# A change to a kernel

A Trainium2 kernel in Tile. Each change is traced through the code before it is run; then its result is given, and at the end why.

## The inputs

From the reference program:

~~~python
D_MODEL = 1024
BATCH = 1
SEQ = 256
DEPTH = 2
MEM_LEN = 256
HEAD_DIM = 64
N_SB_HEADS = 8
N_FOX_HEADS = 8
N_MEM_HEADS = 4
MEM_HEAD_DIM = 128
SB_W = N_SB_HEADS * HEAD_DIM
FOX_W = N_FOX_HEADS * HEAD_DIM
MEM_W = N_MEM_HEADS * MEM_HEAD_DIM
N_BRANCH = 3
IN_W = 3 * SB_W + 3 * FOX_W + N_FOX_HEADS + MEM_W
D_FF = ((8 * D_MODEL // 3 + 127) // 128) * 128
Q_BLOCK = 128
RMS_EPS = 1e-6
N_A_LAYERS = DEPTH // 2
N_B_LAYERS = DEPTH - N_A_LAYERS
CONV_WIDTH = 3
D_FF_2 = 2816
N_HEADS = 8
QK_NOPE_DIM = 128
QK_ROPE_DIM = 64
V_HEAD_DIM = 128
Q_LORA_RANK = 512
KV_LORA_RANK = 256
ROPE_THETA = 10000.0
_drawn_inputs = setup_inputs
def setup_inputs(seed=0):
    out = dict(first_inputs(seed))
    for name, value in second_inputs(seed + 1).items():
        if name != "x":
            out[name + "_2"] = value
    return out
def setup_inputs(seed=0):
    import zlib
    import numpy as np
    out = dict(_drawn_inputs(seed))
    spreads = {}
    factors = {'mem_norm_g': 4.584,
     'b_gate': 5.597,
     'a_mix_norm_2': 3.342,
     'b_mix_norm_2': 8.0,
     'b_q_norm_2': 8.0,
     'kv_in_norm_2': 8.0,
     'kv_norm_2': 8.0,
     'ffn_norm_2': 5.321,
     'final_norm_2': 2.793}
    for name, (base, spread) in spreads.items():
        noise = np.random.default_rng([zlib.crc32(name.encode()), seed]).standard_normal(out[name].shape)
        drawn = base * np.exp(spread * noise) if base else spread * noise
        out[name] = __import__('jax').numpy.asarray(drawn.astype(out[name].dtype))
    for name, factor in factors.items():
        out[name] = (out[name] * factor).astype(out[name].dtype)
    return out
~~~

## The kernel

This version passes the check below. Parts that the changes do not touch are left out, as marked.

~~~python
import math
from contextlib import ExitStack
import numpy as np
import concourse.bass as bass
import concourse.tile as tile
from concourse import mybir
F32 = mybir.dt.float32
F32R = mybir.dt.float32r
AF = mybir.ActivationFunctionType
ALU = mybir.AluOpType
AX = mybir.AxisListType
PSUM = bass.MemoryType.PSUM
DRAM = bass.MemoryType.DRAM
P = 128
D = 1024
S = 256
NT = 2
KD = D // P
DFF = 2816
KF = DFF // P
DEPTH = 2
EPS = 1e-6
NEG = -1.0e30
def _by_k(w):
    return w.reshape(w.shape[0] // P, P, w.shape[1])
def _by_col(w):
    k, n = w.shape[0] // P, w.shape[1] // P
    return w.reshape(k, P, n, P).transpose(2, 1, 0, 3).reshape(n, P, k * P)
def _side_by_side(parts):
    return _by_k(np.concatenate(parts, axis=1))
def _woven(parts):
    return np.stack([_by_col(p) for p in parts], axis=1).reshape(-1, P, parts[0].shape[0])
def _pairs(a):
    n, p, w = a.shape
    return a.reshape(n // 2, 2, p, w).transpose(0, 2, 1, 3).reshape(n // 2, p, 2 * w)
def _head_cols(w, first, width, stride, n):
    return w.reshape(w.shape[0], n, stride)[:, :, first:first + width].reshape(w.shape[0], n * width)
def _halves(w):
    return w.reshape(-1, 2, 4, 64).transpose(0, 2, 1, 3).reshape(w.shape)
def _w_in(I, l):
    w = I["w_in"][l]
    o = np.cumsum([0, 512, 512, 512, 512, 512, 512, 8, 512])
    p = {n: w[:, o[i]:o[i + 1]] for i, n in enumerate(["qs", "ks", "vs", "qf", "kf", "vf", "f", "qm"])}
    return {n: _halves(a) if n in ("qs", "ks", "qf", "kf") else a for n, a in p.items()}
def _br(I, l, name):
    return _pairs(_by_col(I[name][l]))
def _pad_cols(w, n):
    out = np.zeros((w.shape[0], n), w.dtype)
    out[:, :w.shape[1]] = w
    return out
def _three(w):
    a = _by_k(w)
    a = np.concatenate([a, np.zeros((1,) + a.shape[1:], a.dtype)])
    return a.reshape(3, 3, P, -1).transpose(0, 2, 1, 3).reshape(3, P, -1)
def _gains(I):
    rows = []
    for l in range(DEPTH):
        rows += [I["ffn1_pre_g"][l], I["ffn1_post_g"][l], I["mix_pre_g"][l], I["mix_post_g"][l],
                 I["ffn2_pre_g"][l], I["ffn2_post_g"][l]]
    rows += [I["mem_norm_g"], I["a_mix_norm_2"][0], I["ffn_norm_2"][0], I["kv_in_norm_2"],
             I["b_mix_norm_2"][0], I["ffn_norm_2"][1], I["final_norm_2"]]
    rows.append(np.concatenate([I["b_q_norm_2"][0], I["kv_norm_2"], np.zeros(256, np.float32)]))
    return np.stack(rows)
GAIN = {n: i for i, n in enumerate(
    [f"{n}{l}" for l in range(DEPTH) for n in ("ffn1_pre", "ffn1_post", "mix_pre", "mix_post", "ffn2_pre", "ffn2_post")]
    + ["mem", "a_mix", "ffnA", "kv_in", "b_mix", "ffnB", "final", "small"])}
def _per_partition(I):
    cols = []
    for l in range(DEPTH):
        cols.append(I["b_gate"][l].reshape(24, P).T)
    cols.append(I["a_conv_2"][0].reshape(3, 8, P).transpose(2, 1, 0).reshape(P, 24))
    for l in range(DEPTH):
        cols.append(I["ffn_conv_2"][l].reshape(3, 44, P).transpose(2, 1, 0).reshape(P, 132))
    bf = np.zeros((P, DEPTH), np.float32)
    bf[:8] = I["b_forget"].T
    cols.append(bf)
    return np.ascontiguousarray(np.concatenate(cols, axis=1))
PP_BGATE, PP_ACONV, PP_FCONV, PP_BF, PP_N = 0, 48, 72, 336, 338
def _consts():
    i = np.arange(P)
    after = (i[:, None] > i[None, :])
    strict = (i[:, None] < i[None, :])
    cmask = np.where(i[None, :] <= i[:, None], 0.0, NEG)
    inv = (1.0 / (np.float32(10000.0) ** (np.arange(0, 64, 2, dtype=np.float32) / np.float32(64)))).astype(np.float32)
    ang = np.arange(S, dtype=np.float32)[:, None] * inv[None, :]
    cos, sin = np.cos(ang).astype(np.float32), np.sin(ang).astype(np.float32)
    tok = lambda a: a.reshape(NT, P, 32).transpose(1, 0, 2).reshape(P, 64)
    ones = np.ones((P, P))
    return np.concatenate([after, ones, strict, cmask, tok(cos), tok(sin)], axis=1).astype(np.float32)
C_AFTER, C_ONES, C_STRICT, C_CMASK, C_COS, C_SIN, C_N = 0, 128, 256, 384, 512, 576, 640
class Act:
    def __init__(self, prog, nk):
        n = -(-nk // 4)
        self.hi = [prog.t4(F32R, "acth") for _ in range(n)]
        self.lo = [prog.t4(F32R, "actl") for _ in range(n)]
    def h(self, k, ts=slice(0, S)):
        return self.hi[k // 4][:, k % 4, ts]
    def l(self, k, ts=slice(0, S)):
        return self.lo[k // 4][:, k % 4, ts]
    def part(self, k, n, t):
        ts = slice(t * P, t * P + P)
        return [x[k // 4][:, k % 4:k % 4 + n, ts] for x in (self.hi, self.lo)]
    def blocks(self, k, n):
        return [x[k // 4][:, k % 4:k % 4 + n] for x in (self.hi, self.lo)]
class Task:
    def __init__(self, gen, due):
        self.gen, self.due, self.alive = gen, due, True
class Program:
    NW = 8
    NB4 = 18
    NB2 = 13
    NR = 5
    NG = 3
    FINE = 3
    DELAY = dict(h1=500, across=5000, first=4000, pT=3000, sb_half=16000, sb_z=3500, sb_ln=4500, sb_cum=2000, sb_w=3000,
                 sb_o=2600, decay=8000, fox_gap=4000, att_o=1000, fox_p=7000, mem_gap=4000, mem_p=6500, mem_norm=20000,
                 conv0=3000, conv_gap=3000, cf_gap=3000, kv=6000, q=4000, rope=4500, lat_gap=3500, lat_o=500,
                 lat_p=5000, n_conv=4000, n_ffnA=4000, n_q=4000, n_mla=4000, n_ffn1=11000, n_mix=6500, n_ffn2=6500)
    TAIL = 6
    HEAD = 6
    HEAD0 = 2
    WARM = 4
    def __init__(self, nc, tc, ctx, stop=None):
        self.nc, self.tc, self.stop = nc, tc, stop
        self.sources = {}
        pool = lambda name, **kw: ctx.enter_context(tc.tile_pool(name=name, bufs=1, **kw))
        self.cp, self.wp, self.ap_, self.sp = pool("const"), pool("w"), pool("act"), pool("work")
        self.pm, self.pz, self.pt = [pool(n, space=PSUM) for n in ("pmm", "pz", "ptr")]
        self.dp = pool("dram", space=DRAM)
        self.now, self.tasks, self.inside = 0.0, [], False
    def spawn(self, gen, delay=0):
        t = Task(gen, self.now + delay)
        self.tasks.append(t)
        self.pump()
        return t
    def step(self, t):
        self.inside = True
        try:
            t.due = max(self.now, t.due) + next(t.gen)
        except StopIteration:
            t.alive = False
            self.tasks.remove(t)
        self.inside = False
    def pump(self):
        while not self.inside:
            due = [t for t in self.tasks if t.due <= self.now]
            if not due:
                return
            self.step(min(due, key=lambda t: t.due))
    def tick(self, ns):
        self.now += ns
        self.pump()
    def join(self, *tasks):
        assert not self.inside
        for t in tasks:
            while t is not None and t.alive:
                n = min(self.tasks, key=lambda t: t.due)
                self.now = max(self.now, n.due)
                self.step(n)
    def following(self, task, gen):
        yield from self.wait(task)
        yield from gen
    def wait(self, *tasks):
        while any(t.alive for t in tasks):
            yield 400
    def t4(self, dt=F32, name="t4", shape=(4, S)):
        return self.ap_.tile([P] + list(shape), dt, tag="t4", bufs=self.NB4, name=name)
    def t2(self, dt=F32, name="t2", shape=(512,)):
        return self.sp.tile([P] + list(shape), dt, tag="t2", bufs=self.NB2, name=name)
    def col(self, n, name):
        return self.sp.tile([P, n], F32, tag="col", bufs=16, name=name)
    def mm_bank(self, name="mm"):
        return self.pm.tile([P, 512], F32, tag="mm", bufs=4, name=name)
    def z_bank(self):
        return self.pz.tile([P, 512], F32, tag="z", bufs=2, name="z")
    def tr_bank(self):
        return self.pt.tile([P, 512], F32, tag="tr", bufs=2, name="tr")
    def dram(self, name, shape, fn):
        self.sources[name] = fn
        return self.nc.dram_tensor(name, tuple(shape), F32, kind="ExternalInput").ap()
    def weights(self, name, n, w, fn):
        return self.dram(name, (n, P, w), fn)
    def take(self, src, i, parts=1):
        nc, w = self.nc, src.shape[2]
        raw = self.wp.tile([P, 1024], F32, tag="raw", bufs=self.NR, name="raw")
        hi = self.wp.tile([P, 1024], F32R, tag="hi", bufs=self.NW, name="hi")
        lo = self.wp.tile([P, 1024], F32R, tag="lo", bufs=self.NW, name="lo")
        for a in range(0, w, w // parts):
            cs = slice(a, a + w // parts)
            nc.sync.dma_start(out=raw[:, cs], in_=src[i][:, cs])
            self.last_hi = nc.scalar.copy(out=hi[:, cs], in_=raw[:, cs])
            nc.vector.tensor_tensor(out=lo[:, cs], in0=raw[:, cs], in1=hi[:, cs].bitcast(F32), op=ALU.subtract)
        return hi, lo
    def gain(self, name, half=False):
        g = self.sp.tile([P, D], F32, tag="gain", bufs=self.NG, name="gain")
        self.nc.sync.dma_start(out=g, in_=self.gains[GAIN[name]].partition_broadcast(P))
        if half:
            self.nc.gpsimd.tensor_scalar(out=g, in0=g, scalar1=0.5, scalar2=1.0, op0=ALU.mult, op1=ALU.mult)
        return g
    def mm_a(self, outs, x, k, t, hi, lo, first, last):
        nc = self.nc
        ts = slice(t * P, t * P + P)
        for ps, cs in outs:
            nc.tensor.matmul(ps, x.h(k, ts), hi[:, cs], start=first, stop=False)
            nc.tensor.matmul(ps, x.h(k, ts), lo[:, cs], start=False, stop=False)
        for ps, cs in outs:
            nc.tensor.matmul(ps, x.l(k, ts), hi[:, cs], start=False, stop=last)
        self.tick(sum(3 * ps.shape[1] / 2.4 for ps, _ in outs))
    def mm_b(self, ps, x, hi, lo, nk, base=0):
        nc = self.nc
        for k in range(nk):
            c = slice(base + k * P, base + k * P + P)
            nc.tensor.matmul(ps, hi[:, c], x.h(k), start=k == 0, stop=False)
            nc.tensor.matmul(ps, hi[:, c], x.l(k), start=False, stop=False)
            nc.tensor.matmul(ps, lo[:, c], x.h(k), start=False, stop=k == nk - 1)
            self.tick(3 * S / 2.4)
    def cols_b(self, src, blocks, x, nk, per, evac):
        ps = chunk = None
        for b in blocks:
            if b % per == 0:
                chunk = self.take(src, b // per)
            if b % 2 == 0:
                ps = self.mm_bank().rearrange("p (a q) -> p a q", q=S)
            self.mm_b(ps[:, b % 2], x, *chunk, nk, base=(b % per) * nk * P)
            if b % 2:
                evac(b - 1, ps)
    def rows_a(self, chunks, outs, x, done, head=0, tail=0, ready=(None, None)):
        nk = len(chunks)
        held = []
        ready = list(ready)
        def run(t, part):
            self.join(ready[t])
            for k, c in part:
                self.mm_a(outs[t], x, k, t, *c, first=k == 0, last=k == nk - 1)
        for k in range(nk):
            held.append((k, chunks[k]()))
            if k < head:
                run(0, held[-1:])
# ... lines 239 to 251 left out
        for t in range(NT):
            self.join(ready[t])
            run(t, held[:-self.FINE])
            for o in outs[t]:
                for k, c in held[-self.FINE:]:
                    self.mm_a([o], x, k, t, *c, first=k == 0, last=k == nk - 1)
            done(t)
    def whole(self, src, nk, per=1, parts=1):
        kept = {}
        def one(k):
            if k % per == 0:
                kept[0] = self.take(src, k // per, parts if k == 0 else 1)
            w = src.shape[2] // per
            return [c[:, (k % per) * w:(k % per) * w + w] for c in kept[0]]
        return [lambda k=k: one(k) for k in range(nk)]
    def banks(self, n, w=512):
        ps = [[self.mm_bank(f"acc{t}{a}")[:, :w] for a in range(n)] for t in range(NT)]
        return ps, [[(p, slice(w * a, w * a + w)) for a, p in enumerate(ps[t])] for t in range(NT)]
    def split(self, dst, src, lo_engine=None):
        self.nc.scalar.copy(out=dst[0], in_=src)
        (lo_engine or self.nc.vector).tensor_tensor(out=dst[1], in0=src, in1=dst[0].bitcast(F32), op=ALU.subtract)
    def transposed(self, *parts):
        ps, w = self.tr_bank(), 0
        for n in parts:
            for c in range(n.shape[1] // P):
                self.nc.tensor.transpose(ps[:, w * P:w * P + P], n[:, c * P:c * P + P], self.ident)
                w += 1
        self.tick(w * 107)
        return ps[:, :w * P].rearrange("p (c q) -> p c q", q=P)
    def transpose_split(self, n, dst):
        self.split(dst, self.transposed(n))
    def rstd(self, sums):
        nc = self.nc
        v, r = self.col(1, "v"), self.col(1, "r")
        if len(sums) == 2:
            nc.vector.tensor_scalar(out=v, in0=sums[0], scalar1=sums[1], scalar2=EPS, op0=ALU.add, op1=ALU.add)
        else:
            nc.vector.tensor_scalar(out=v, in0=sums[0], scalar1=EPS, scalar2=None, op0=ALU.add)
        nc.gpsimd.tensor_tensor(out=r, in0=v, in1=self.mhalf, op=ALU.pow)
        return r
    def mean_sq(self, src, scale):
        junk = self.sp.tile([P, 512], F32, tag="junk", bufs=1, name="junk")
        ss = self.col(1, "ss")
        self.nc.scalar.activation(out=junk[:, :src.shape[1]], in_=src, func=AF.Square, scale=scale, accum_out=ss)
        return ss
    def row_rstd(self, h):
        return self.rstd([self.mean_sq(h[:, a * 512:a * 512 + 512], 1.0 / math.sqrt(D)) for a in range(2)])
    def nrm(self, w=512):
        return self.sp.tile([P, 512], F32, tag="nrm", bufs=3, name="nrm")[:, :w]
    def scaled(self, src, r, g):
        n = self.nrm(src.shape[1])
        self.nc.vector.scalar_tensor_tensor(out=n, in0=src, scalar=r, in1=g, op0=ALU.mult, op1=ALU.mult)
        return n
    def pre_gain(self, t, g, x, r, delay):
        h = self.h[t]
        ns = []
        for a in range(2):
            cs = slice(a * 512, a * 512 + 512)
            ns.append(self.nrm())
            self.nc.vector.tensor_tensor(out=ns[a], in0=h[:, cs], in1=g[:, cs], op=ALU.mult)
        yield delay
        for a in range(2):
            self.transpose_split(ns[a], x.part(4 * a, 4, t))
        if r is not None:
            self.nc.gpsimd.tensor_copy(out=r[:, t:t + 1], in_=self.row_rstd(h))
    def pre_norm(self, t, g, x, delay, h=None):
        h = self.h[t] if h is None else h
        r = self.row_rstd(h)
        ns = [self.scaled(h[:, a * 512:a * 512 + 512], r, g[:, a * 512:a * 512 + 512]) for a in range(2)]
        yield delay
        for a in range(2):
            self.transpose_split(ns[a], x.part(4 * a, 4, t))
    def residual(self, t, ps, post):
        nc, h = self.nc, self.h[t]
        if post is not None:
            r = self.rstd([self.mean_sq(p, 1.0 / math.sqrt(D)) for p in ps])
        for a in range(2):
            cs = slice(a * 512, a * 512 + 512)
            if post is None:
                nc.vector.tensor_tensor(out=h[:, cs], in0=ps[a], in1=h[:, cs], op=ALU.add)
                continue
            y = self.sp.tile([P, 512], F32, tag="y", bufs=2, name="y")
            nc.vector.scalar_tensor_tensor(out=y, in0=ps[a], scalar=r, in1=post[:, cs], op0=ALU.mult, op1=ALU.mult)
            nc.vector.tensor_tensor(out=h[:, cs], in0=h[:, cs], in1=y, op=ALU.add)
    def row_scales(self):
        return self.sp.tile([P, NT], F32, tag="rows", bufs=2, name="rows")
    def across(self, r, ready):
        rb = self.sp.tile([P, S], F32, tag="rb", bufs=1, name="rb")
        def make():
            nc = self.nc
            yield from self.wait(*ready)
            ds = []
            for t in range(NT):
                d = self.sp.tile([P, P], F32, tag="diag", bufs=2, name="diag")
                nc.vector.tensor_scalar(out=d, in0=self.ident, scalar1=r[:, t:t + 1], scalar2=None, op0=ALU.mult)
                ds.append(d)
            yield self.DELAY["across"]
            ps = self.tr_bank()
            for t in range(NT):
                nc.tensor.matmul(ps[:, t * P:t * P + P], self.ones32, ds[t], start=True, stop=True)
            nc.vector.tensor_copy(out=rb, in_=ps[:, :S])
        return rb, self.spawn(make())
    def both(self, rb):
        return rb.unsqueeze(1).broadcast_to((P, 2, S))
    def out_proj(self, src, nk, x, post, nxt, tail=None, before={}):
        ps, outs = self.banks(2)
        tasks = []
        tail = self.TAIL if tail is None else tail
        def then(t):
            self.residual(t, ps[t], post)
            yield from nxt(t)
        chunks = self.whole(src, nk)
        def chunk(k):
            self.join(*before.get(k, ()))
            return chunks[k]()
        self.rows_a([lambda k=k: chunk(k) for k in range(nk)], outs, x, lambda t: tasks.append(self.spawn(then(t))), tail=tail)
        return tasks
    def ffn(self, name, gw, uw, dw, l, x, r, ready, mid, nxt, early=None):
        nc = self.nc
        head = self.weights(f"{name}_gu0", KD, 1024, lambda I: _side_by_side([I[gw][l][:, :512], I[uw][l][:, :512]]))
        src = self.weights(f"{name}_gu", 36, 1024, lambda I: _woven([I[gw][l][:, 512:], I[uw][l][:, 512:]]))
        dsrc = self.weights(f"{name}_dn", KF, D, lambda I: _by_k(I[dw][l]))
        hT = Act(self, KF)
        ps, outs = self.banks(2)
        def first(t):
            sg, a = self.t2(name="sg"), self.t2(name="ga")
            nc.scalar.activation(out=sg, in_=ps[t][0], func=AF.Silu, scale=r[:, t:t + 1])
            nc.vector.scalar_tensor_tensor(out=a, in0=ps[t][1], scalar=r[:, t:t + 1], in1=sg, op0=ALU.mult, op1=ALU.mult)
            yield self.DELAY["first"]
            self.transpose_split(a, hT.part(0, 4, t))
        rb, made = self.across(r, ready)
        self.rows_a(self.whole(head, KD, parts=2 if early else 1), outs, x, lambda t: self.spawn(first(t)), head=early or self.HEAD, ready=ready)
        rb = self.both(rb)
        self.join(made)
        for c in range(4, KF):
            bank = self.mm_bank("gu").rearrange("p (a q) -> p a q", q=S)
# ... lines 388 to 394 left out
        return self.out_proj(dsrc, KF, hT, mid(), nxt)
    def softmax(self, z, nh, nk, scale):
        nc = self.nc
        m, sums = self.col(nh, "m"), self.col(nh, "sums")
        p = self.t2(name="p", shape=(nh, nk))
        nc.vector.tensor_reduce(out=m, in_=z, axis=AX.X, op=ALU.max, negate=True)
        if scale != 1.0:
            nc.vector.tensor_scalar(out=m, in0=m, scalar1=scale, scalar2=None, op0=ALU.mult)
        for i in range(nh):
            self.last_exp = nc.scalar.activation(out=p[:, i], in_=z[:, i], func=AF.Exp, bias=m[:, i:i + 1], scale=scale,
                                                 accum_out=sums[:, i:i + 1])
        return p, sums
    def weighted(self, p, sums, nh, nk, v, d, o):
        nc = self.nc
        pT = self.t2(name="pT", shape=(nh, nk // P, P))
        nc.scalar.copy(out=pT.rearrange("p h a q -> p (h a) q"), in_=self.transposed(p.rearrange("p h k -> p (h k)")))
        yield self.DELAY["pT"]
        ps = self.tr_bank()
        for i in range(nh):
            for a in range(nk // P):
                nc.tensor.matmul(ps[:, i * d:i * d + d], pT[:, i, a], v(a, i), start=a == 0, stop=a == nk // P - 1)
        self.tick(nh * (nk // P) * 4 * d / 2.4)
        r = self.col(nh, "rinv")
# ... lines 418 to 420 left out
    def keep_before(self, x, engine):
        x = x.rearrange("p (j q) -> p j q", q=P)
        engine.tensor_tensor(out=x, in0=x, in1=self.strict.unsqueeze(1).broadcast_to((P, 4, P)), op=ALU.mult)
    def stick_breaking(self, q, k, v, x):
        tasks = []
        for e in range(2):
            tasks.append(self.spawn(self.stick_breaking_half(e, q, k, v, x)))
            yield self.DELAY["sb_half"]
        yield from self.wait(*tasks)
    def stick_breaking_half(self, e, q, k, v, x):
        nc = self.nc
        rows = slice(64 * e, 64 * e + 64)
        units = []
        for a, b in ((1, 1), (0, 1), (0, 0)):
            z = self.z_bank()
            for j in range(4):
                nc.tensor.matmul(z[:, j * P:j * P + P], k[rows, j, a * P:a * P + P], q[rows, j, b * P:b * P + P],
                                 start=True, stop=True)
            self.tick(860)
            lb, ln = self.t2(name="lb"), self.t2(name="ln")
            nc.scalar.activation(out=lb, in_=z, func=AF.Abs)
            nc.scalar.activation(out=lb, in_=lb, func=AF.Exp, scale=-1.0)
            nc.scalar.activation(out=lb, in_=lb, func=AF.Ln, bias=1.0)
            nc.vector.scalar_tensor_tensor(out=lb, in0=z, scalar=0.0, in1=lb, op0=ALU.min, op1=ALU.subtract)
# ... lines 445 to 448 left out
            self.split(hl, ln, nc.gpsimd)
            units.append((a, b, lb, hl))
            yield self.DELAY["sb_z"]
        yield self.DELAY["sb_ln"]
        w, keep = {}, None
        for a, b, lb, hl in units:
            cum = self.tr_bank()
            nc.tensor.matmul(cum, self.after, hl[0], start=True, stop=False)
            nc.tensor.matmul(cum, self.after, hl[1], start=False, stop=a == b)
            if a < b:
                nc.tensor.matmul(cum, self.ones, keep[0], start=False, stop=False)
                nc.tensor.matmul(cum, self.ones, keep[1], start=False, stop=True)
            self.tick(430 if a == b else 860)
            keep = hl
            nc.vector.tensor_tensor(out=lb, in0=cum, in1=lb, op=ALU.add)
# ... lines 464 to 466 left out
            w[a, b] = lb
            yield self.DELAY["sb_cum"]
        yield self.DELAY["sb_w"]
        o = []
        for b in range(NT):
            ps = self.tr_bank()
            for j in range(4):
                for a in range(b + 1):
                    nc.tensor.matmul(ps[:, j * 64:j * 64 + 64], w[a, b][:, j * P:j * P + P], v[:, a, (4 * e + j) * 64:(4 * e + j) * 64 + 64],
                                     start=a == 0, stop=a == b)
            self.tick(4 * (b + 1) * 107)
            o.append(self.t2(name="o")[:, :S])
            nc.vector.tensor_copy(out=o[b], in_=ps[:, :S])
        yield self.DELAY["sb_o"]
        for b in range(NT):
            self.transpose_split(o[b], x.part(2 * e, 2, b))
    def decay(self, f, bias, got):
# ... lines 484 to 486 left out
        nc.scalar.activation(out=sp, in_=f, func=AF.Abs, bias=b8)
        nc.scalar.activation(out=sp, in_=sp, func=AF.Exp, scale=-1.0)
        nc.scalar.activation(out=sp, in_=sp, func=AF.Ln, bias=1.0)
        nc.vector.tensor_scalar(out=m, in0=f, scalar1=b8, scalar2=0.0, op0=ALU.add, op1=ALU.min)
        nc.vector.tensor_tensor_scan(out=c, data0=m, data1=sp, initial=0.0, op0=ALU.add, op1=ALU.subtract)
        cd = self.dp.tile([8, S], F32, tag="cd", bufs=2, name="cd")
# ... lines 493 to 497 left out
        cq = self.sp.tile([P, NT, 8], F32, tag="cq", bufs=1, name="cq")
        tr = self.tr_bank()
        for t in range(NT):
            nc.tensor.transpose(tr[:, t * 8:t * 8 + 8], c[:, t * P:t * P + P], self.ident[:8, :8])
        nc.vector.tensor_copy(out=cq, in_=tr[:, :16].rearrange("p (t h) -> p t h", h=8))
        c0 = self.t4(name="c0", shape=(8, P))
# ... lines 504 to 508 left out
    def forgetting(self, q, k, v, decay, x, before):
        yield from self.wait(*before)
        o = [self.t2(name="o", shape=(8, 64)) for _ in range(NT)]
        for t in range(NT):
            nh = 4 // (t + 1)
            tasks = []
            for e in range(2):
                for j0 in range(0, 4, nh):
                    tasks.append(self.spawn(self.forgetting_unit(t, e, j0, nh, q, k, v, decay, o[t])))
                    yield self.DELAY["fox_gap"]
            yield from self.wait(*tasks)
            yield self.DELAY["att_o"]
            self.transpose_split(o[t].rearrange("p h d -> p (h d)"), x.part(0, 4, t))
    def forgetting_unit(self, t, e, j0, nh, q, k, v, decay, o):
        nc = self.nc
        cq, ck, c0 = decay
        n = (t + 1) * P
        rows = slice(64 * e, 64 * e + 64)
        z = self.z_bank().rearrange("p (h k) -> p h k", k=n)
        for i in range(nh):
            nc.tensor.matmul(z[:, i], q[rows, j0 + i, t * P:t * P + P], k[rows, j0 + i, :n], start=True, stop=True)
        self.tick(860)
        h0 = 4 * e + j0
        for i in range(nh):
            h = h0 + i
            key = c0[:, h] if t == 0 else ck[h // 4][:, h % 4]
            nc.vector.scalar_tensor_tensor(out=z[:, i], in0=z[:, i], scalar=cq[:, t, h:h + 1], in1=key,
                                           op0=ALU.add, op1=ALU.subtract)
# ... lines 537 to 539 left out
    def memory_attention(self, q, k, v, x, before):
        yield from self.wait(*before)
        o = [self.t2(name="o", shape=(4, P)) for _ in range(NT)]
        for t in range(NT):
            tasks = []
            for h0 in range(0, 4, 2):
                tasks.append(self.spawn(self.memory_unit(t, h0, q, k, v, o[t])))
                yield self.DELAY["mem_gap"]
            yield from self.wait(*tasks)
            yield self.DELAY["att_o"]
            self.transpose_split(o[t].rearrange("p h d -> p (h d)"), x.part(0, 4, t))
    def memory_unit(self, t, h0, q, k, v, o):
        nc = self.nc
        z = self.z_bank().rearrange("p (h k) -> p h k", k=S)
        for i in range(2):
            nc.tensor.matmul(z[:, i], q[:, h0 + i, t * P:t * P + P], k[:, h0 + i], start=True, stop=True)
        self.tick(860)
        p, sums = self.softmax(z, 2, S, P ** -0.5)
        yield self.DELAY["mem_p"]
        yield from self.weighted(p, sums, 2, S, lambda a, i: v[:, a, (h0 + i) * P:(h0 + i) * P + P], P, o[:, h0:h0 + 2])
    def to_sbuf(self, dst, scale=None):
        def evac(b, ps):
            if scale is None:
                self.nc.vector.tensor_copy(out=dst[:, b:b + 2], in_=ps)
            else:
                self.nc.scalar.mul(out=dst[:, b:b + 2], in_=ps, mul=scale)
        return evac
    def memory_norm(self):
        x, g = Act(self, KD), self.gain("mem")
        def one(t):
            m = self.t4(name="memrow", shape=(D,))
            self.nc.sync.dma_start(out=m, in_=self.mem[t * P:t * P + P, :])
            yield from self.pre_norm(t, g, x, self.DELAY["mem_norm"], h=m)
        return x, [self.spawn(one(t)) for t in range(NT)]
    def memory_kv(self, l, x, ready):
        nc = self.nc
        ksrc = self.weights(f"mem_k{l}", 4, 1024, lambda I: _by_col(I["w_mem_kv"][l][:, :512]))
        vsrc = self.weights(f"mem_v{l}", 4, 1024, lambda I: _pairs(_by_k(I["w_mem_kv"][l][:, 512:])))
        k = self.t4(name="mem_k")
        v = self.t4(name="mem_v", shape=(NT, 512))
        self.join(*ready)
        self.cols_b(ksrc, range(4), x, KD, 1, self.to_sbuf(k))
        ps, outs = self.banks(1)
        self.rows_a(self.whole(vsrc, KD, 2), outs, x, lambda t: nc.scalar.copy(out=v[:, t], in_=ps[t][0]))
        return k, v
    def mixer(self, l, x, ready, mem, post, nxt):
# ... lines 586 to 594 left out
        ps, outs = self.banks(2)
        def done(t):
            nc.scalar.copy(out=vs[:, t], in_=ps[t][0])
            nc.vector.tensor_copy(out=vf[:, t], in_=ps[t][1])
        self.rows_a(self.whole(src_v, KD), outs, x, done, ready=ready, tail=2)
        def proj(n, scale=None):
            dst = self.t4(name=n)
            self.cols_b(part(n), range(4), x, KD, 1, self.to_sbuf(dst, scale))
            return dst
# ... lines 604 to 610 left out
        tasks = [self.spawn(self.stick_breaking(qs, ks, vs, o[0]))]
# ... lines 612 to 616 left out
        def bias(b, ps):
            for i in range(2):
                j = b + i
                c = PP_BGATE + 24 * l + j
                nc.vector.tensor_scalar(out=gates[j // 4][:, j % 4], in0=ps[:, i], scalar1=self.pp[:, c:c + 1], scalar2=None, op0=ALU.add)
# ... lines 622 to 642 left out
    def conv3(self, y, ps, col):
        nc = self.nc
        w = [self.pp[:, col + i:col + i + 1] for i in range(3)]
        nc.scalar.mul(out=y, in_=ps, mul=w[2])
        for i in (1, 2):
            nc.vector.scalar_tensor_tensor(out=y[:, i:], in0=ps[:, :S - i], scalar=w[2 - i], in1=y[:, i:], op0=ALU.mult, op1=ALU.add)
    def conv_mixer(self, x, r, ready, nxt):
# ... lines 650 to 655 left out
        ps = [[self.mm_bank("ca"), self.mm_bank("cb")[:, :S]] for _ in range(NT)]
        outs = [[(p[0], slice(0, 512)), (p[1], slice(512, 768))] for p in ps]
        rows = []
        def first(t):
            cc, p, b = [self.t2(name=n)[:, :S] for n in ("cc", "cp", "cb")]
            nc.scalar.mul(out=cc, in_=ps[t][0][:, :S], mul=r[:, t:t + 1])
            nc.vector.scalar_tensor_tensor(out=p, in0=ps[t][0][:, S:], scalar=r[:, t:t + 1], in1=cc, op0=ALU.mult, op1=ALU.mult)
            nc.scalar.mul(out=b, in_=ps[t][1], mul=r[:, t:t + 1])
            rows.append((p, b))
            if t:
                self.spawn(second(), self.DELAY["conv0"])
        def finish(c, p, b):
            z = self.t2(name="cz")[:, :S]
            self.conv3(z, p, PP_ACONV + 3 * c)
            nc.vector.tensor_tensor(out=z, in0=b, in1=z, op=ALU.mult)
            return z
        def second():
            for c in range(2):
                s = slice(c * P, c * P + P)
                ps = self.transposed(*[rows[t][i][:, s] for i in range(2) for t in range(NT)]).rearrange("p (i t) q -> p i (t q)", i=2)
                self.split([d[:, 0] for d in y.blocks(c, 1)], finish(c, ps[:, 0], ps[:, 1]), nc.gpsimd)
                yield self.DELAY["conv_gap"]
        rb, made = self.across(r, ready)
        self.rows_a(self.whole(head, KD), outs, x, first, head=self.HEAD, ready=ready)
        self.join(made)
        for c in range(2, KD):
            bank, bank2 = self.mm_bank("cv"), self.mm_bank("cv")
# ... lines 683 to 693 left out
    def conv_ffn(self, l, x, r, ready, nxt):
# ... lines 695 to 700 left out
        ps, outs = self.banks(2)
        rows = []
        def finish(c, gu):
            y = self.t2(name="cy", shape=(2, S))
            for i in range(2):
                self.conv3(y[:, i], gu[:, i], PP_FCONV + 132 * l + 3 * (c + KF * i))
            nc.scalar.activation(out=y[:, 0], in_=y[:, 0], func=AF.Silu)
            nc.gpsimd.tensor_tensor(out=y[:, 0], in0=y[:, 0], in1=y[:, 1], op=ALU.mult)
            self.split([d[:, 0] for d in hT.blocks(c, 1)], y[:, 0], nc.gpsimd)
        def first(t):
            gu = [self.t2(name=n) for n in ("cg", "cu")]
            nc.scalar.mul(out=gu[0], in_=ps[t][0], mul=r[:, t:t + 1])
            nc.vector.tensor_scalar(out=gu[1], in0=ps[t][1], scalar1=r[:, t:t + 1], scalar2=None, op0=ALU.mult)
            rows.append(gu)
            if t:
                self.spawn(second(), self.DELAY["conv0"])
        def second():
            for c in range(4):
                s = slice(c * P, c * P + P)
                finish(c, self.transposed(*[rows[t][i][:, s] for i in range(2) for t in range(NT)]).rearrange("p (i t) q -> p i (t q)", i=2))
                yield self.DELAY["cf_gap"]
        rb, made = self.across(r, ready)
        self.rows_a(self.whole(head, KD), outs, x, first, head=self.HEAD, ready=ready)
        rb = self.both(rb)
        self.join(made)
        for c in range(4, KF):
            bank = self.mm_bank("cf").rearrange("p (a q) -> p a q", q=S)
# ... lines 728 to 733 left out
    def rope(self, src, n, t):
        nc = self.nc
        out = self.t2(name="rope")[:, :n * 64].rearrange("p (n h c) -> p n h c", h=2, c=32)
        tmp = self.t2(name="ropet")[:, :n * 64].rearrange("p (n h c) -> p n h c", h=2, c=32)
        x = src.rearrange("p (n h c) -> p n h c", h=2, c=32)
        cs, sn = [self.cst[:, c + 32 * t:c + 32 * t + 32].unsqueeze(1).broadcast_to((P, n, 32)) for c in (C_COS, C_SIN)]
        for a in range(2):
            nc.vector.tensor_tensor(out=out[:, :, a], in0=x[:, :, a], in1=cs, op=ALU.mult)
            nc.vector.tensor_tensor(out=tmp[:, :, a], in0=x[:, :, 1 - a], in1=sn, op=ALU.mult)
        nc.gpsimd.tensor_tensor(out=out[:, :, 0], in0=out[:, :, 0], in1=tmp[:, :, 0], op=ALU.subtract)
        nc.gpsimd.tensor_tensor(out=out[:, :, 1], in0=out[:, :, 1], in1=tmp[:, :, 1], op=ALU.add)
        return out.rearrange("p n h c -> p (n h c)")
    def latent(self, xk, xq, rows, ready, nxt):
        nc = self.nc
        s_dkv = self.weights("dkv", 3, 960, lambda I: _three(I["w_dkv_2"]))
# ... lines 749 to 755 left out
        def factor(ps, t, n):
            c, rr = self.col(1, "c"), self.col(1, "rr")
            nc.gpsimd.tensor_scalar(out=c, in0=rows[:, t:t + 1], scalar1=1.0 / math.sqrt(n), scalar2=1.0, op0=ALU.mult, op1=ALU.mult)
            nc.gpsimd.tensor_tensor(out=rr, in0=self.rstd([self.mean_sq(ps, c)]), in1=rows[:, t:t + 1], op=ALU.mult)
            return rr
        ckv, cq = Act(self, 2), Act(self, 4)
        kr = self.t2(name="kr")[:, :S]
        ps1 = [self.mm_bank("dkv")[:, :320] for _ in range(NT)]
        def kv(t):
            ps = ps1[t]
            n = self.scaled(ps[:, :256], factor(ps[:, :256], t, 256), g[:, 512:768])
            rk = self.rope(ps[:, 256:320], 1, t)
            two = self.t2(name="kr2")[:, :P]
            for e in range(2):
                nc.vector.tensor_scalar(out=two[:, e * 64:e * 64 + 64], in0=rk, scalar1=rows[:, t:t + 1], scalar2=None, op0=ALU.mult)
            yield self.DELAY["kv"]
            self.transpose_split(n, ckv.part(0, 2, t))
            nc.vector.tensor_copy(out=kr[:, t * P:t * P + P], in_=self.transposed(two)[:, 0])
        tkv = []
        self.rows_a(self.whole(s_dkv, KD, 3)[:KD], [[(p, slice(0, 320))] for p in ps1], xk, lambda t: tkv.append(self.spawn(kv(t))),
                    head=KD, ready=ready[0])
        ps2, outs2 = self.banks(1)
        def qlat(t):
            n = self.scaled(ps2[t][0], factor(ps2[t][0], t, 512), g[:, :512])
            yield self.DELAY["q"]
            self.transpose_split(n, cq.part(0, 4, t))
        tq = []
        self.rows_a(self.whole(s_dq, KD, 2), outs2, xq, lambda t: tq.append(self.spawn(qlat(t))), head=KD, ready=ready[1])
        put = lambda dst, eng: (lambda b, ps: eng(out=dst[b // 4][:, b % 4:b % 4 + 2], in_=ps))
        self.join(*tkv)
        kn = [self.t4(name="kn") for _ in range(2)]
        self.cols_b(s_uk, range(8), ckv, 2, 4, put(kn, nc.vector.tensor_copy))
        self.join(*tq)
        qr = self.t4(name="qr")
        ps4, outs4 = self.banks(1)
        def qrope(t):
            n = self.rope(ps4[t][0], 8, t)
            yield self.DELAY["rope"]
            nc.scalar.copy(out=qr[:, :, t * P:t * P + P], in_=self.transposed(n))
        tr = []
        self.rows_a(self.whole(s_uqr, 4, 2), outs4, cq, lambda t: tr.append(self.spawn(qrope(t))), tail=2)
        qn = [self.t4(name="qn") for _ in range(2)]
        self.cols_b(s_uqn, range(4), cq, 4, 2, put(qn, nc.scalar.copy))
        self.join(*tr)
        v = [self.t4(name="mv", shape=(8, P)) for _ in range(NT)]
        o = [self.t4(name="mo", shape=(8, P)) for _ in range(NT)]
        x = Act(self, KD)
        self.v_done = []
        att = [self.spawn(self.latent_half(0, qn, kn, qr, kr, v, o, x, []))]
        ps3, outs3 = self.banks(2)
        def done_v(t):
            for a in range(2):
                (nc.scalar.copy if a else nc.vector.tensor_copy)(out=v[t].rearrange("p h d -> p (h d)")[:, 512 * a:512 * a + 512], in_=ps3[t][a])
            self.v_done.append(t)
        self.rows_a(self.whole(s_uv, 2), outs3, ckv, done_v)
        self.cols_b(s_uqn, range(4, 8), cq, 4, 2, put(qn, nc.scalar.copy))
        att.append(self.spawn(self.latent_half(1, qn, kn, qr, kr, v, o, x, att[:1])))
        return self.out_proj(s_o, KD, x, None, nxt, tail=4, before={0: att[:1], 4: att[1:]})
    def latent_half(self, e, qn, kn, qr, kr, v, o, x, before):
        tasks = [[], []]
        for t, j0 in ((0, 0), (1, 0), (1, 2)):
            tasks[t].append(self.spawn(self.latent_unit(t, e, j0, qn, kn, qr, kr, v, o[t])))
            yield self.DELAY["lat_gap"]
        for t in range(NT):
            yield from self.wait(*tasks[t])
            yield self.DELAY["lat_o"]
            self.transpose_split(o[t].rearrange("p h d -> p (h d)")[:, 512 * e:512 * e + 512], x.part(4 * e, 4, t))
    def latent_unit(self, t, e, j0, qn, kn, qr, kr, v, o):
        nc = self.nc
        n, nh = (t + 1) * P, 4 // (t + 1)
        rows = slice(64 * e, 64 * e + 64)
        z = self.z_bank().rearrange("p (h k) -> p h k", k=n)
        for i in range(nh):
            j = j0 + i
            nc.tensor.matmul(z[:, i], qn[e][:, j, t * P:t * P + P], kn[e][:, j, :n], start=True, stop=False)
            nc.tensor.matmul(z[:, i], qr[rows, j, t * P:t * P + P], kr[rows, :n], start=False, stop=True)
        self.tick(1720)
        nc.vector.tensor_tensor(out=z[:, :, n - P:], in0=z[:, :, n - P:], in1=self.cmask.unsqueeze(1).broadcast_to((P, nh, P)), op=ALU.add)
        p, sums = self.softmax(z, nh, n, 192.0 ** -0.5)
        yield self.DELAY["lat_p"]
        while len(self.v_done) < NT:
            yield 400
        h0 = 4 * e + j0
        yield from self.weighted(p, sums, nh, n, lambda a, i: v[a][:, h0 + i], P, o[:, h0:h0 + nh])
    def run(self, out):
        nc = self.nc
        self.gains = self.dram("gains", (20, D), _gains)
        ident = self.dram("ident", (P, P), lambda I: np.eye(P, dtype=np.float32))
        cst = self.dram("consts", (P, C_N), lambda I: _consts())
        ppd = self.dram("pp", (P, PP_N), _per_partition)
        xin = self.dram("x", (S, D), lambda I: I["x"].reshape(S, D))
        self.mem = self.dram("mem", (S, D), lambda I: I["mem"].reshape(S, D))
        self.h = [self.cp.tile([P, D], F32, tag=f"h{t}", name=f"h{t}") for t in range(NT)]
        self.ident = self.cp.tile([P, P], F32, name="ident")
        self.mhalf = self.cp.tile([P, 1], F32, name="mhalf")
        self.ones32 = self.cp.tile([P, P], F32, name="ones32")
        nc.vector.memset(self.mhalf, -0.5)
        nc.vector.memset(self.ones32, 1.0)
        g = self.cp.tile([P, KD], F32, name="g0")
        gd = self.dram("g0", (P, KD), lambda I: I["ffn1_pre_g"][0].reshape(KD, P).T)
        self.cst = self.cp.tile([P, C_N], F32, name="cst")
        self.pp = self.cp.tile([P, PP_N], F32, name="pp")
        self.strict = self.cst[:, C_STRICT:C_STRICT + P]
        self.cmask = self.cst[:, C_CMASK:C_CMASK + P]
        self.tri = self.cp.tile([P, 2 * P], F32R, name="tri")
        self.after, self.ones = self.tri[:, :P], self.tri[:, P:]
        def consts():
            nc.sync.dma_start(out=self.cst, in_=cst)
            nc.sync.dma_start(out=self.pp, in_=ppd)
            nc.scalar.copy(out=self.tri, in_=self.cst[:, C_AFTER:C_AFTER + 2 * P])
        x, r = Act(self, KD), self.row_scales()
        def rows(t):
            for a in range(2):
                cs = slice(a * 512, a * 512 + 512)
                nc.sync.dma_start(out=self.h[t][:, cs], in_=xin[t * P:t * P + P, cs])
                if t == a == 0:
                    nc.sync.dma_start(out=self.ident, in_=ident)
                    nc.sync.dma_start(out=g, in_=gd)
            yield self.DELAY["h1"] if t else 1e6
            for a in range(2):
                ps = self.transposed(self.h[t][:, a * 512:a * 512 + 512])
                hi, lo = x.part(4 * a, 4, t)
                for i in range(4):
                    gc = g[:, 4 * a + i:4 * a + i + 1]
                    nc.scalar.mul(out=hi[:, i], in_=ps[:, i], mul=gc)
                    nc.vector.scalar_tensor_tensor(out=lo[:, i], in0=ps[:, i], scalar=gc, in1=hi[:, i].bitcast(F32),
                                                   op0=ALU.mult, op1=ALU.subtract)
            with self.tc.issue_after(self.last_hi.ins):
                nc.gpsimd.tensor_copy(out=r[:, t:t + 1], in_=self.row_rstd(self.h[t]))
        self.tc.keep_in_program_order(nc.scalar.preload_act_table_set("silu_and_others"))
        ready = [self.spawn(rows(0))]
        warm = self.z_bank()
        for _ in range(self.WARM):
            nc.tensor.matmul(warm[:, :P], self.ones32, self.ones32, start=True, stop=True)
        ready.append(self.spawn(self.following(ready[0], rows(1))))
        state = (x, r, ready)
        for l in range(DEPTH):
            state = self.layer(l, *state, consts if l == 0 else None)
            if state is None:
                return self.emit(out)
        x2, r2, g2 = Act(self, KD), self.row_scales(), self.gain("ffnA")
        ready = self.conv_mixer(*state, lambda t: self.pre_gain(t, g2, x2, r2, self.DELAY["n_conv"]))
        if self.stop == "conv":
            return self.emit(out, ready)
        gk, gq = self.gain("kv_in"), self.gain("b_mix")
        xk, xq, r3 = Act(self, KD), Act(self, KD), self.row_scales()
        ready = self.conv_ffn(0, x2, r2, ready, lambda t: self.pre_gain(t, gk, xk, r3, self.DELAY["n_ffnA"]))
        ready = [ready, [self.spawn(self.following(ready[t], self.pre_gain(t, gq, xq, None, self.DELAY["n_q"]))) for t in range(NT)]]
        if self.stop == "ffnA":
            return self.emit(out, ready[0])
        x4, r4, g4 = Act(self, KD), self.row_scales(), self.gain("ffnB")
        ready = self.latent(xk, xq, r3, ready, lambda t: self.pre_gain(t, g4, x4, r4, self.DELAY["n_mla"]))
        if self.stop == "mla":
            return self.emit(out, ready)
        gf = self.gain("final")
        def final(t):
            if self.stop != "ffnB":
                r = self.row_rstd(self.h[t])
                for a in range(2):
                    cs = slice(a * 512, a * 512 + 512)
                    nc.sync.dma_start(out=out[t * P:t * P + P, cs], in_=self.scaled(self.h[t][:, cs], r, gf[:, cs]))
            yield 0
        self.join(*self.conv_ffn(1, x4, r4, ready, final))
        if self.stop == "ffnB":
            self.emit(out)
    def layer(self, l, x, r, ready, consts):
        x2 = Act(self, KD)
        mem, g = [], []
        def mid():
            if consts:
                consts()
            mem.extend(self.memory_norm())
            g.append(self.gain(f"mix_pre{l}"))
            return self.gain(f"ffn1_post{l}", half=True)
        ready = self.ffn(f"ffn1_{l}", "ffn1_w_gate", "ffn1_w_up", "ffn1_w_down", l, x, r, ready, mid,
                         lambda t: self.pre_norm(t, g[0], x2, self.DELAY["n_ffn1"]), early=None if l else self.HEAD0)
        if self.stop == f"ffn1_{l}":
            return self.join(*ready, *mem[1])
        post2, pre2 = self.gain(f"mix_post{l}"), self.gain(f"ffn2_pre{l}")
        x3, r3 = Act(self, KD), self.row_scales()
        ready = self.mixer(l, x2, ready, mem, post2, lambda t: self.pre_gain(t, pre2, x3, r3, self.DELAY["n_mix"]))
        if self.stop == f"mix_{l}":
            return self.join(*ready)
        x4, r4 = Act(self, KD), self.row_scales()
        def mid2():
            g.append(self.gain("ffn1_pre1" if l == 0 else "a_mix"))
            return self.gain(f"ffn2_post{l}", half=True)
        ready = self.ffn(f"ffn2_{l}", "ffn2_w_gate", "ffn2_w_up", "ffn2_w_down", l, x3, r3, ready, mid2,
                         lambda t: self.pre_gain(t, g[1], x4, r4, self.DELAY["n_ffn2"]))
        if self.stop == f"ffn2_{l}":
            return self.join(*ready)
        return x4, r4, ready
    def emit(self, out, ready=()):
        self.join(*ready)
        for t in range(NT):
            self.nc.sync.dma_start(out=out[t * P:t * P + P, :], in_=self.h[t])
_ARRAYS = {}
def build(stop=None):
    import concourse.bacc as bacc
    nc = bacc.Bacc("TRN2", target_bir_lowering=False, num_devices=1, dynamic_dma_scratch_size=1024)
    out = nc.dram_tensor("out", (S, D), F32, kind="ExternalOutput").ap()
    with tile.TileContext(nc) as tc, ExitStack() as ctx:
        prog = Program(nc, tc, ctx, stop)
        with tc.manual_schedule(engines={mybir.EngineType.PE}):
            prog.run(out)
    return nc, prog.sources
def kernel(**inputs):
    from concourse.bass_utils import run_bass_kernel_spmd
    nc, sources = build()
    I = {k: np.asarray(v) for k, v in inputs.items()}
    arrays = {name: np.ascontiguousarray(fn(I)) for name, fn in sources.items()}
    r = run_bass_kernel_spmd(nc, [arrays], core_ids=[0])
    return r.results[0]["out"].reshape(1, S, D)
~~~

## The check

Each version is built for the chip and then run in the instruction-level simulator with its race detector on. The run must end, and the outputs must be finite and agree with the reference within bounds. A version can fail by a data race, a semaphore race, a deadlock, NaN or inf, wrong values, a read of memory that it has not written, or a refusal by the build. The simulator fills memory that was never written with NaN and refuses most reads of bytes that still belong to an earlier tile. Tile gives a tile its slot at its first write; tiles of one tag take their slots in the order in which the code first writes them, while other ready work may be reordered; a deadlock over slots is found when the kernel is built. The race detector takes semaphore waits and drains, with what follows from them, as order. Queue order serves between TensorE's matmuls and transposes, except in the row-tile case below; on another engine it does not order a compute instruction's write after an earlier compute instruction's read, whatever the distance. It also counts as data races, when nothing orders them, two engines on one PSUM bank and 32-partition quadrant, reads included; two matmuls from different row tiles of one tiling mode into one bank and quadrant; and two Pool instructions in which different Q7 cores both read or both write the same 16 partitions, the cores being counted from each operand's start partition. A wait on an engine's compute instruction covers its earlier compute instructions. Most reads of SBUF or PSUM bytes last written under another tensor's name are refused, padding included.

## Change 1, to the kernel above

~~~diff
--- before.py
+++ after.py
@@ -112,7 +112,7 @@
     NR = 5
     NG = 3
     FINE = 3
-    DELAY = dict(h1=500, across=5000, first=4000, pT=3000, sb_half=16000, sb_z=3500, sb_ln=4500, sb_cum=2000, sb_w=3000,
+    DELAY = dict(h1=500, scale=4500, across=5000, first=4000, pT=3000, sb_half=16000, sb_z=3500, sb_ln=4500, sb_cum=2000, sb_w=3000,
                  sb_o=2600, decay=8000, fox_gap=4000, att_o=1000, fox_p=7000, mem_gap=4000, mem_p=6500, mem_norm=20000,
                  conv0=3000, conv_gap=3000, cf_gap=3000, kv=6000, q=4000, rope=4500, lat_gap=3500, lat_o=500,
                  lat_p=5000, n_conv=4000, n_ffnA=4000, n_q=4000, n_mla=4000, n_ffn1=11000, n_mix=6500, n_ffn2=6500)
@@ -120,6 +120,7 @@
     HEAD = 6
     HEAD0 = 2
     WARM = 4
+    WARM2 = 5
     def __init__(self, nc, tc, ctx, stop=None):
         self.nc, self.tc, self.stop = nc, tc, stop
         self.sources = {}
@@ -127,7 +128,7 @@
         self.cp, self.wp, self.ap_, self.sp = pool("const"), pool("w"), pool("act"), pool("work")
         self.pm, self.pz, self.pt = [pool(n, space=PSUM) for n in ("pmm", "pz", "ptr")]
         self.dp = pool("dram", space=DRAM)
-        self.now, self.tasks, self.inside = 0.0, [], False
+        self.now, self.tasks, self.inside, self.scales = 0.0, [], False, []
     def spawn(self, gen, delay=0):
         t = Task(gen, self.now + delay)
         self.tasks.append(t)
@@ -339,7 +340,8 @@
         rb = self.sp.tile([P, S], F32, tag="rb", bufs=1, name="rb")
         def make():
             nc = self.nc
-            yield from self.wait(*ready)
+            yield from self.wait(*ready, *self.scales)
+            self.scales = []
             ds = []
             for t in range(NT):
                 d = self.sp.tile([P, P], F32, tag="diag", bufs=2, name="diag")
@@ -880,13 +882,20 @@
                     nc.scalar.mul(out=hi[:, i], in_=ps[:, i], mul=gc)
                     nc.vector.scalar_tensor_tensor(out=lo[:, i], in0=ps[:, i], scalar=gc, in1=hi[:, i].bitcast(F32),
                                                    op0=ALU.mult, op1=ALU.subtract)
+            self.scales.append(self.spawn(scale(t), self.DELAY["scale"]))
+        def scale(t):
             with self.tc.issue_after(self.last_hi.ins):
                 nc.gpsimd.tensor_copy(out=r[:, t:t + 1], in_=self.row_rstd(self.h[t]))
+            yield 0
+        def warm(n):
+            ps = self.z_bank()
+            for _ in range(n):
+                nc.tensor.matmul(ps[:, :P], self.ones32, self.ones32, start=True, stop=True)
         self.tc.keep_in_program_order(nc.scalar.preload_act_table_set("silu_and_others"))
         ready = [self.spawn(rows(0))]
-        warm = self.z_bank()
-        for _ in range(self.WARM):
-            nc.tensor.matmul(warm[:, :P], self.ones32, self.ones32, start=True, stop=True)
+        warm(self.WARM)
+        self.join(*ready)
+        warm(self.WARM2)
         ready.append(self.spawn(self.following(ready[0], rows(1))))
         state = (x, r, ready)
         for l in range(DEPTH):
~~~

### Trace

1. Hunks in order.
   - `DELAY` gains `scale=4500`.
   - `WARM2 = 5` is added.
   - `self.scales` starts as `[]`.
   - `across.make` waits on `*ready, *self.scales`, then empties the list. Its later reads touch `r[:, t:t+1]`, tag "rows", shape [128, 2].
   - `rows(t)` no longer writes `r`. It spawns `scale(t)` 4500 later, and `scale(t)` writes `r[:, t:t + 1]`.
   - `warm(n)` takes a z bank on each call.
   - `self.join(*ready)` now runs row 0 before any weight chunk is taken. Five more matmuls follow.

2. Is the second z bank legal? Tag "z" has `bufs=2`, so the first call takes one slot and the second call the other. Each matmul writes 128 fp32 columns of one bank with `start=True` from `ones32`, which a memset filled. Both writes are on TensorE, and nothing reads these banks. A later `z_bank()` user gets its release wait from the framework. This place closes.

3. Does the early join break row 0? `rows(0)` has yielded 1e6, so `join` sets `now` to 1e6 and steps it. It uses `self.h[0]`, `ident` and `g`, whose DMAs were all issued before that yield. Its two `transposed` calls tick 4*107 each, 856 in all, while `inside` is true. Call T0 = 1e6 + 856. `scale(0)` is spawned with due T0 + 4500, and the pump returns at once because `inside` holds.

4. Is `self.last_hi` set when `scale(0)` runs? The join ends as soon as row 0 is dead, and `scale(0)` is not yet due. `take` sets `last_hi` in `rows_a` before the first `mm_a`, so before any tick. The attribute exists by T0 + 4500. The Square ACTIVATE is ordered behind a hi copy that does not depend on `r`, so no cycle forms. This closes.

5. Who writes `r`, and when in code order? `following(ready[0], rows(1))` starts at T0, issues its DMAs and yields 500, giving due T0 + 500. `layer(0)` then reaches `ffn`, where `self.across(r, ready)` spawns `make`, whose first step runs immediately at T0.

6. What does that wait hold? The call `self.wait(*ready, *self.scales)` unpacks its arguments when it is called. `ready` holds two tasks. `self.scales` holds exactly one, `scale(0)`. `rows(1)` appends `scale(1)` only at its end, which has not run. The wait therefore covers row 0, row 1 and `scale(0)`, but not `scale(1)`.

7. Could the clock still put `scale(1)` first? `rows_a` is called with `head=2`.
   - Chunk 0: `mm_a` ticks 2*3*512/2.4 = 1280, so now is T0 + 1280. `make` polls and then `rows(1)` steps, in order of due time. `rows(1)` ticks another 856, so now is T0 + 2136. It spawns `scale(1)` with due T0 + 6636.
   - Chunk 1: now is T0 + 3416. `make` polls, sees `scale(0)` alive, and gets due T0 + 3816.
   - Next `mm_a`: now is T0 + 4696. `make` (3816) polls again and gets due T0 + 5096. `scale(0)` (4500) then runs, writes `r[:, 0:1]` and ends after `yield 0`.
   - Next `mm_a`: now is T0 + 5976. `make` (5096) finds every awaited task dead and proceeds. `scale(1)` is due only at T0 + 6636.

8. Part of `rows_a` is left out. Do those lines matter to step 7? Printed ticks come from `mm_a`: 1280, or 640 for a single output. To bring both scales due before `make` polls again, one advance would have to pass from T0 + 3416 beyond T0 + 6636, more than 3220. No such tick is printed. A join also steps tasks in order of due time, so it would step `make` before `scale(1)`. The unseen lines are not relied on beyond that.

9. What does `make` read at that point? It executes `nc.vector.tensor_scalar(out=d, in0=self.ident, scalar1=r[:, t:t + 1], ...)` for t = 0 and t = 1. Column 0 has its `tensor_copy` earlier in the code. Column 1 has none. Dependencies follow code order, so the later `scale(1)` write is held behind this read as a write after read. The two are ordered, in the wrong direction, so this is not a data race.

10. What are those bytes? `r` is the first "rows" tile ever written, in a tag of its own with `bufs=2`, so no earlier tile held the slot. The tile received its slot at the column 0 write, so a slot exists and the build has no missing allocation to object to. Column 1 was never written and holds the NaN fill. Multiplying `ident` by NaN makes all of `ds[1]` NaN. The `ones32` matmul carries this into `ps[:, 128:256]`, then `rb` takes it, and `rb = self.both(rb)` is prepared for the later gate/up blocks, whose body is left out.

11. Remaining places. `first(0)` reads `r[:, 0:1]` after all eight chunks, well after `scale(0)`. `first(1)` comes later still, after `scale(1)` at T0 + 6636. Both are in order. Later `across` calls find `self.scales` empty, and their `pre_gain` tasks write `r` before they end, so those waits suffice. `self.scales = []` also discards `scale(1)`, so nobody ever awaits it.

12. Weighing. The certain fault is the argument list frozen at `make`'s first step, which lets the `diag` build for row 1 precede the write of `r[:, 1:2]`. It holds on every schedule because it is fixed in code order. The bytes were never written, so the cause borders on G. The slot belongs to no earlier tile, however, and the simulator supplies NaN there, so the forecast is that NaN is met on the way, at `diag`.

Verdict before the run: it produces NaN or inf (chance of passing: 4 in 100).

### Result

The version read memory that it had not written, or went out of bounds.

~~~text
RuntimeError: Attempt to read data for sbuf tensor rows_95 (id: 19) accessed memory that's uninitialized
~~~

## Trying a fix

Steps 6 and 9 found this fault. The uninitialized tensor `rows_95` (id: 19) is `r` under tag "rows"; the bytes are `r[:, 1:2]`, read for `ds[1]`. `self.scales` must be unpacked only after both row tasks have ended. No other printed wait has this slip.

~~~diff
--- before.py
+++ after.py
@@ -341,5 +341,6 @@
         def make():
             nc = self.nc
-            yield from self.wait(*ready, *self.scales)
+            yield from self.wait(*ready)
+            yield from self.wait(*self.scales)
             self.scales = []
             ds = []
~~~

`rows(1)` appends `scale(1)` before its task dies, so the second wait sees both scale tasks and column 1 is written before `diag` reads it. `make` now passes near T0 + 8536, and `join(made)` still covers it. Column 1 waits for a hi copy taken earlier in the code, so no cycle is seen. The head chunks' left-out handling and a fault hidden by the early join are the remaining risks, both small. Chance of passing: 90 in 100.

The patched version passed the check.

The pass confirms that collecting the scale tasks after the row waits cures the fault; the patched version was not run on a chip. Nothing of the change is given up, and the added wait is needed order. The forecast has `make` pass near T0 + 8536. That figure rests on left-out lines of `rows_a`. No other printed place needs mending.

## Why change 1 failed

Two rules decide it: a list unpacked into a generator call fixes its members at the call, and Tile's dependencies follow the order in which the instructions are emitted. In the kernel before the change `rows(t)` wrote `r` itself, so waiting on `ready` sufficed.

A chip would be harmed too: `diag`, and through it the second half of `rb`, would take whatever SBUF held, since the write is emitted after the read (not run).

The trace in hindsight. The cause was right, but the kind of failure was not: the run was refused at the read, before any NaN could be reported. Steps 6, 7 and 9 decided it.

Step 12 is false: "the forecast is that NaN is met on the way". The simulator stopped at the read, so the `ones32` matmul of step 10 was not reached with that value.

Step 8 is false in its number: "more than 3220". `make` becomes due 400 after its poll, so `scale(1)` at T0 + 6636 comes first once the clock passes T0 + 6236 with `scale(0)` still alive, a jump above 2820 from T0 + 3416. Printed ticks of 1280 stay below that too.

Steps 7 and 8 rested partly on `rows_a`, of which lines are left out; the failing result settles that doubt for the order of the read and the write.

To carry over. When a write moves out of an awaited task into one spawned later, check whether every waiter that needs the write collects its task list after that spawn, or is placed after the write in some other way.
